# A change to a kernel

A Trainium2 kernel in Tile. Each change is traced through the code before it is run; then its result is given, and at the end why.

## The inputs

From the reference program:

~~~python
D_MODEL = 2048
BATCH = 1
SEQ = 256
DEPTH = 2
HEAD_DIM = 128
MIX_WIDTH = D_MODEL
A_HEADS = 4
A_NOPE = 128
A_ROPE = 64
A_V = 128
Q_LORA_RANK = 448
KV_LORA_RANK = 512
B_HEADS = 6
B_KV_HEADS = 2
B_GROUP = B_HEADS // B_KV_HEADS
GRID_W = 64
C_HEADS = 6
C_BRANCHES = ((128, 1), (512, 4), (2048, 16))
D_FF = 4 * D_MODEL
ROPE_THETA = 10000.0
Q_BLOCK = 128
EPS = 1e-6
NEG_INF = -1e30
IN_SIZES = (Q_LORA_RANK, KV_LORA_RANK, A_ROPE,
            B_HEADS * HEAD_DIM, B_KV_HEADS * HEAD_DIM, B_KV_HEADS * HEAD_DIM,
            C_HEADS * HEAD_DIM, C_HEADS * HEAD_DIM, C_HEADS * HEAD_DIM)
IN_WIDTH = sum(IN_SIZES)
OUT_SIZES = (A_HEADS * A_V, B_HEADS * HEAD_DIM, C_HEADS * HEAD_DIM)
kernel_name = "hymba_style_mla_gqa2d_dilated_encoder"
_drawn_inputs = setup_inputs
def setup_inputs(seed: int = 0) -> dict:
    key = jax.random.key(seed)
    ks = jax.random.split(key, 16)
    f32 = jnp.float32
    def nrm(k, shape, scale):
        return jax.random.normal(k, shape, f32) * scale
    def gain(k, shape):
        return 1.0 + 0.02 * jax.random.normal(k, shape, f32)
    return {
        "x": jax.random.normal(ks[0], (BATCH, SEQ, D_MODEL), f32),
        "ln1_g": gain(ks[1], (DEPTH, D_MODEL)),
        "w_in": nrm(ks[2], (DEPTH, D_MODEL, IN_WIDTH), D_MODEL ** -0.5),
        "g_q_a": gain(ks[3], (DEPTH, Q_LORA_RANK)),
        "w_uq": nrm(ks[4], (DEPTH, Q_LORA_RANK, A_HEADS * (A_NOPE + A_ROPE)), Q_LORA_RANK ** -0.5),
        "g_kv_a": gain(ks[5], (DEPTH, KV_LORA_RANK)),
        "w_ukv": nrm(ks[6], (DEPTH, KV_LORA_RANK, A_HEADS * (A_NOPE + A_V)), KV_LORA_RANK ** -0.5),
        "g_qn_b": gain(ks[7], (DEPTH, HEAD_DIM)),
        "g_kn_b": gain(ks[8], (DEPTH, HEAD_DIM)),
        "g_out": gain(ks[9], (DEPTH, MIX_WIDTH)),
        "w_out": nrm(ks[10], (DEPTH, MIX_WIDTH, D_MODEL), MIX_WIDTH ** -0.5),
        "ln2_g": gain(ks[11], (DEPTH, D_MODEL)),
        "w_ff1": nrm(ks[12], (DEPTH, D_MODEL, D_FF), D_MODEL ** -0.5),
        "w_ff2": nrm(ks[13], (DEPTH, D_FF, D_MODEL), D_FF ** -0.5),
        "ln_f_g": gain(ks[14], (D_MODEL,)),
    }
def setup_inputs(seed=0):
    import zlib
    import numpy as np
    out = dict(_drawn_inputs(seed))
    spreads = {}
    factors = {'g_q_a': 8.0,
     'g_kv_a': 4.593,
     'g_qn_b': 6.376,
     'g_kn_b': 6.73,
     'g_out': 2.99,
     'ln2_g': 3.117,
     'ln_f_g': 2.822}
    for name, (base, spread) in spreads.items():
        noise = np.random.default_rng([zlib.crc32(name.encode()), seed]).standard_normal(out[name].shape)
        drawn = base * np.exp(spread * noise) if base else spread * noise
        out[name] = __import__('jax').numpy.asarray(drawn.astype(out[name].dtype))
    for name, factor in factors.items():
        out[name] = (out[name] * factor).astype(out[name].dtype)
    return out
~~~

## The kernel

This version passes the check below. Parts that the changes do not touch are left out, as marked.

~~~python
import math
from collections import defaultdict
from contextlib import ExitStack
import concourse.bass as bass
import concourse.tile as tile
from concourse import mybir
from concourse.masks import make_identity
from concourse._compat import with_exitstack
F32 = mybir.dt.float32
F32R = mybir.dt.float32r
AF = mybir.ActivationFunctionType
ALU = mybir.AluOpType
AX = mybir.AxisListType
PSUM = bass.MemoryType.PSUM
P = 128
T = 256
D = 2048
KT = 16
DEPTH = 2
EPS = 1e-6
NG = 58
HL_BUFS = 5
RAW_BUFS = 3
WARM = 12
def split_chunks(n):
    return [n] if n <= 1024 else [n // 2, n // 2]
GROUP = {"s": 0, "a": 0, "b": 0, "u": 1, "v": 0, "c": 0, "o": 2, "p": 2, "w": 2, "f": 3, "g": 4}
NGROUP = 5
# ... lines 29 to 39 left out
    cols = {"ur": 1024, "o": 1280, "w": 1536}
    return [(n, cols.get(n, cols.get(n[0], 2048))) for n in names]
UNITS = layer_units()
POS = {n: i for i, (n, _) in enumerate(UNITS)}
# ... lines 44 to 53 left out
):
# ... lines 55 to 57 left out
    const = ctx.enter_context(tc.tile_pool(name="const", bufs=1))
    sb = ctx.enter_context(tc.tile_pool(name="sb", bufs=1))
    ps = ctx.enter_context(tc.tile_pool(name="ps", bufs=1, space=PSUM))
    uid = [0]
    def nm(s):
        uid[0] += 1
        return f"{s}_{uid[0]}"
    def ring(dt=F32):
        return sb.tile([P, 512], dt, tag="ring", name=nm("ring"), bufs=24)
    def hxt():
        return sb.tile([P, 512], F32R, tag="hx", name=nm("hx"), bufs=16)
    def t1k():
        return sb.tile([P, T], F32, tag="t", name=nm("t"), bufs=9)
    def z2():
        return sb.tile([P, 512], F32, tag="z2", name=nm("z2"), bufs=4)
    def stat(n):
        return sb.tile([P, n], F32, tag=f"st{n}", name=nm("st"), bufs=8)
    def accbank():
        return ps.tile([P, 512], F32, tag="acc", name=nm("acc"), bufs=4)
    def attbank():
        return ps.tile([P, 512], F32, tag="att", name=nm("att"), bufs=3)
# ... lines 79 to 97 left out
    def load_part(u, c0, c1):
        g, o, n = unit_src[u]
        if c0 == 0:
            raw_t[u] = sb.tile([P, 2048], F32, tag="raw", name=nm("raw"), bufs=RAW_BUFS)
        src = ws[g][o:o + P * n].rearrange("(p n) -> p n", n=n)
        sp.dma_start(out=raw_t[u][:, c0:c1], in_=src[:, c0:c1])
    def load_to(u):
        while loaded[0] < min(u, len(units)):
            load_part(loaded[0], 0, unit_src[loaded[0]][2])
            loaded[0] += 1
    def split_to(c):
        while splitted[0] < min(c, len(chunks)):
# ... lines 110 to 113 left out
            hi = sb.tile([P, 1024], F32R, tag="hi", name=nm("hi"), bufs=HL_BUFS)
            lo = sb.tile([P, 1024], F32R, tag="lo", name=nm("lo"), bufs=HL_BUFS)
# ... lines 116 to 121 left out
    ones = const.tile([P, P], F32, name="ones")
    pool.memset(ones, 1.0)
    small = ps.tile([P, 512], F32, name="small")
    for _ in range(WARM):
        pe.matmul(small[:, :P], ones, ones, start=True, stop=True)
    g_sb = const.tile([P, 2 * NG + 16], F32, name="g_sb")
    act.dma_start(out=g_sb, in_=gains)
    xt = [const.tile([P, 2 * T], F32, name=f"xt{g}") for g in range(8)]
    for g in range(8):
# ... lines 131 to 136 left out
    ident = const.tile([P, P], F32, name="ident")
    make_identity(nc, ident)
    nhalf = const.tile([P, 16], F32, name="nhalf")
    pool.memset(nhalf, -0.5)
    def xs(m):
        return xt[m // 2][:, (m % 2) * T:(m % 2 + 1) * T]
    def gcol(l, base, k):
        c = l * NG + base + k
        return g_sb[:, c:c + 1]
    G_LN1, G_LN2, G_OUT, G_QA, G_KVA, G_QN, G_KN = 0, 16, 32, 48, 52, 56, 57
    def scaled_split(dst, src, g):
        act.activation(out=dst[:, :T], in_=src, func=AF.Copy, scale=g)
        dve.scalar_tensor_tensor(out=dst[:, T:], in0=src, scalar=g, in1=dst[:, :T].bitcast(F32),
                                 op0=ALU.mult, op1=ALU.subtract)
    def new_acc():
        return sb.tile([P, T], F32, tag="sacc", name=nm("sacc"), bufs=3)
    def add_sq(acc, src, first, n=P):
        if first:
            pool.tensor_tensor(out=acc[:n], in0=src, in1=src, op=ALU.mult)
            return
        s = sb.tile([P, 512], F32, tag="sq", name=nm("sq"), bufs=2)
        pool.tensor_tensor(out=s[:n, :T], in0=src, in1=src, op=ALU.mult)
        pool.tensor_tensor(out=acc[:n], in0=acc[:n], in1=s[:n, :T], op=ALU.add)
    nsum = [0]
    def sums_tile():
        nsum[0] += 1
        c = 16 * (nsum[0] % 8)
        return small[:, c:c + 16]
    def token_sums(b, col, src):
        for tb in range(2):
            pe.matmul(b[:, col + tb:col + tb + 1], src[:, tb * P:(tb + 1) * P], ones[:, 0:1],
                      start=True, stop=True)
    def rsqrt_mean(sums, n, w):
        ms = stat(w)
        r = stat(w)
        dve.tensor_scalar(out=ms, in0=sums, scalar1=1.0 / n, scalar2=EPS, op0=ALU.mult, op1=ALU.add)
        pool.tensor_tensor(out=r, in0=ms, in1=nhalf[:, :w], op=ALU.pow)
        return r
    def bcast_diag(r):
        d = t1k()
        for i in range(2):
            dve.tensor_scalar(out=d[:, i * P:(i + 1) * P], in0=ident, scalar1=r[:, i:i + 1], scalar2=None,
                              op0=ALU.mult)
        return d
    def bcast_mm(d):
        b = small[:, T:]
        for i in range(2):
            pe.matmul(b[:, i * P:(i + 1) * P], ones, d[:, i * P:(i + 1) * P], start=True, stop=True)
        return b
    def bcast_copy(b):
        t = rb_tile()
        act.activation(out=t, in_=b, func=AF.Copy)
        return t
    def rb_tile():
        return sb.tile([P, T], F32, tag="rb", name=nm("rb"), bufs=3)
    def zevac(acc, dst):
        t = t1k()
        act.activation(out=t, in_=acc[:, T:], func=AF.Copy)
        dve.tensor_tensor(out=dst, in0=acc[:, :T], in1=t, op=ALU.add)
    def resid3(acc, m):
        t = t1k()
        act.activation(out=t, in_=acc[:, T:], func=AF.Copy)
        dve.tensor_tensor(out=xs(m), in0=acc[:, :T], in1=xs(m), op=ALU.add)
        pool.tensor_tensor(out=xs(m), in0=xs(m), in1=t, op=ALU.add)
    def resid(acc, m):
        dve.tensor_tensor(out=xs(m), in0=acc[:, :T], in1=xs(m), op=ALU.add)
        dve.tensor_tensor(out=xs(m), in0=acc[:, T:], in1=xs(m), op=ALU.add)
    sched = defaultdict(list)
    nslots = len(units)
# ... lines 206 to 208 left out
    def wtile(i, t, w=P):
        ids = unit_chunks[i]
        per = chunks[ids[0]][2] // w
        c = ids[t // per]
        o = (t % per) * w
        return hi_t[c][:, o:o + w], lo_t[c][:, o:o + w]
    def mm_tile(i, t0, srcs, acc):
        n = len(srcs)
        for k in range(n):
            h, lo = wtile(i, t0 + k)
            s = srcs[k]
            pe.matmul(acc, h, s, start=k == 0, stop=False)
            pe.matmul(acc[:, T:], lo, s[:, :T], start=False, stop=k == n - 1)
    def layer(l):
        base = l * per_layer
        st = layer_state[l]
        def at(name, pos, f, d=0):
            i = POS[name] if isinstance(name, str) else name
            sched[base + i + d, pos].append(f)
        def define(name, f, e):
            slot_pe[base + POS[name]], slot_ev[base + POS[name]] = f, e
        hx = st["hx"]
        def load_tables():
            st["ta"] = ring()
            act.dma_start(out=st["ta"], in_=tabs[0])
            st["tb"] = ring()
            act.dma_start(out=st["tb"], in_=tabs[1])
        def gain_tables():
            for k, gi in (("tbq", G_QN), ("tbk", G_KN)):
                t = ring()
                dve.tensor_scalar(out=t, in0=st["tb"], scalar1=gcol(l, gi, 0), scalar2=None, op0=ALU.mult)
                st[k] = t
        def rope32(z, tab):
            zc = z.rearrange("p (a t) -> p a t", t=T)
            t2 = z2()
            c = tab[:, 0:T].unsqueeze(1).to_broadcast([P, 2, T])
            s_ = tab[:, T:2 * T].unsqueeze(1).to_broadcast([P, 2, T])
            v2 = t2.rearrange("p (a t) -> p a t", t=T)
            for eng, d, s in ((dve, 96, 64), (pool, 0, 32), (pool, 32, 0), (pool, 64, 96)):
                eng.tensor_tensor(out=v2[d:d + 32], in0=zc[s:s + 32], in1=s_[s:s + 32], op=ALU.mult)
            pool.tensor_tensor(out=zc, in0=zc, in1=c, op=ALU.mult)
            return z, t2
        def rope_add(t1, t2):
            d = ring()
            dve.tensor_tensor(out=d, in0=t1, in1=t2, op=ALU.add)
            return d
        def gemm_acc(name, t0, srcs, acc=None):
            if acc is None:
                acc = accbank()
            mm_tile(base + POS[name], t0, srcs, acc)
            return acc
        at("s1", "post", load_tables)
        at("s3", "post", gain_tables)
        def a_ev(m, acc):
            st["z", m] = t1k()
            zevac(acc, st["z", m])
        def a_hi(m):
            z = st["z", m]
            d = ring(F32R)
            st.setdefault("cq" if m < 4 else "ckv", []).append(d)
            g = gcol(l, G_QA, m) if m < 4 else gcol(l, G_KVA, m - 4)
            act.activation(out=d[:, :T], in_=z, func=AF.Copy, scale=g)
        def a_lo(m):
            z = st["z", m]
            d = st["cq"][m] if m < 4 else st["ckv"][m - 4]
            g = gcol(l, G_QA, m) if m < 4 else gcol(l, G_KVA, m - 4)
            dve.scalar_tensor_tensor(out=d[:, T:], in0=z, scalar=g, in1=d[:, :T].bitcast(F32),
                                     op0=ALU.mult, op1=ALU.subtract)
            if m == 3:
                st["kr"] = sb.tile([P, T], F32, tag="kr", name=nm("kr"), bufs=1)
                dve.tensor_copy(out=st["kr"][64:128], in_=z[64:128])
        def a_sq(m):
            z = st["z", m]
            if m % 4 == 0:
                st["accq" if m < 4 else "acckv"] = new_acc()
            if m == 3:
                add_sq(st["accq"], z[0:64], False, 64)
            else:
                add_sq(st["accq" if m < 4 else "acckv"], z, m % 4 == 0)
        for m in range(8):
            for f in (a_hi, a_lo, a_sq):
                at("s3" if m < 4 else f"a{m}", "post", lambda f=f, m=m: f(m), 1)
        def mk_s(c):
            def f():
                if c == 0:
                    st["accs"] = [accbank() for _ in range(4)]
                for k in range(4):
                    s = hx[4 * c + k]
                    for m in range(4):
                        h, lo = wtile(base + POS[f"s{c}"], 4 * k + m)
                        a = st["accs"][m]
                        pe.matmul(a, h, s, start=c + k == 0, stop=False)
                        pe.matmul(a[:, T:], lo, s[:, :T], start=False, stop=c + k == 6)
            def e():
                if c == 3:
                    for m in range(4):
                        a_ev(m, st["accs"][m])
            define(f"s{c}", f, e)
        def mk_a(m):
            def f():
                st["acc"] = gemm_acc(f"a{m}", 0, hx, attbank() if m < 6 else None)
            define(f"a{m}", f, lambda: a_ev(m, st["acc"]))
        for m in range(4):
            mk_s(m)
            mk_a(4 + m)
        def sums(key, *srcs):
            def f():
                b = st["sum_" + key] = sums_tile()
                for i, s in enumerate(srcs):
                    token_sums(b, 2 * i, s())
            return f
        def diag(key):
            def f():
                st["diag"] = bcast_diag(st[key])
            return f
        def bmm():
            st["bc"] = bcast_mm(st["diag"])
        def bcp(key):
            def f():
                st[key] = bcast_copy(st["bc"])
            return f
        def r1_fin():
            r1 = st["r1"] = rsqrt_mean(st["sum_x"][:, 0:2], D, 2)
            st["r1sq"], st["r1h"] = stat(2), stat(2)
            dve.tensor_tensor(out=st["r1sq"], in0=r1, in1=r1, op=ALU.mult)
            dve.tensor_scalar(out=st["r1h"], in0=r1, scalar1=1.0 / math.sqrt(128), scalar2=None, op0=ALU.mult)
        at("a6", "ext", sums("x", lambda: st["accx"]))
        at("a7", "pre", r1_fin)
        at("a7", "post", diag("r1"))
        at("a7", "ext", bmm)
        at("b0", "pre", bcp("r1b"))
        def kpe():
            z, ta = st["kr"], st["ta"]
            k = ring()
            t1, t2 = t1k(), t1k()
            pool.tensor_tensor(out=t1[64:128], in0=z[64:128], in1=ta[64:128, 0:T], op=ALU.mult)
            dve.tensor_tensor(out=t2[64:96], in0=z[96:128], in1=ta[96:128, T:], op=ALU.mult)
            dve.tensor_tensor(out=t2[96:128], in0=z[64:96], in1=ta[64:96, T:], op=ALU.mult)
            dve.tensor_tensor(out=t1[64:128], in0=t1[64:128], in1=t2[64:128], op=ALU.add)
            dve.tensor_tensor(out=k[64:128, :T], in0=t1[64:128], in1=st["r1b"][64:128], op=ALU.mult)
            act.activation(out=k[0:64, :T], in_=k[64:128, :T], func=AF.Copy)
            st["kpe"] = k
        at("b0", "post", kpe)
        def rq_fin():
            b = st["sum_q"]
            t, r = stat(4), stat(4)
            dve.scalar_tensor_tensor(out=t[:, 0:2], in0=b[:, 0:2], scalar=1.0 / 448, in1=st["r1sq"],
                                     op0=ALU.mult, op1=ALU.mult)
            dve.scalar_tensor_tensor(out=t[:, 2:4], in0=b[:, 2:4], scalar=1.0 / 512, in1=st["r1sq"],
                                     op0=ALU.mult, op1=ALU.mult)
            dve.tensor_scalar(out=t, in0=t, scalar1=EPS, scalar2=None, op0=ALU.add)
            pool.tensor_tensor(out=r, in0=t, in1=nhalf[:, :4], op=ALU.pow)
            st["rq_r"] = r
        def rq_fin2():
            r = st["rq_r"]
            st["rqh"], st["rkv"] = stat(2), stat(2)
            dve.scalar_tensor_tensor(out=st["rqh"], in0=r[:, 0:2], scalar=1.0 / math.sqrt(192), in1=st["r1"],
                                     op0=ALU.mult, op1=ALU.mult)
            dve.tensor_tensor(out=st["rkv"], in0=r[:, 2:4], in1=st["r1"], op=ALU.mult)
        at("b0", "ext", sums("q", lambda: st["accq"], lambda: st["acckv"]))
        at("b1", "pre", rq_fin)
        at("b1", "post", rq_fin2)
        at("b1", "post", diag("rkv"))
        at("b1", "ext", bmm)
        at("un", "pre", bcp("rkvb"))
        def mk_b(m):
            def f():
                st["acc"] = gemm_acc(f"b{m}", 0, hx)
            def e():
                if m == 0:
                    st["bq"] = []
                    st["ssb"] = stat(16)
                if m % 2 == 0:
                    st["zb"] = z2()
                zevac(st["acc"], st["zb"][:, (m % 2) * T:(m % 2 + 1) * T])
            define(f"b{m}", f, e)
        for m in range(8):
            mk_b(m)
        def b_sq():
            s = st["sqb"] = sb.tile([P, 512], F32, tag="sq", name=nm("sq"), bufs=2)
            pool.tensor_tensor(out=s, in0=st["zb"], in1=st["zb"], op=ALU.mult)
        def b_rope(p):
            st["br", p] = rope32(st["zb"], st["tbq"] if p < 3 else st["tbk"])
        def b_rope2(p):
            st["bq"].append(rope_add(*st["br", p]))
        def b_sum_copy(p):
            dve.tensor_copy(out=st["ssb"][:, 4 * p:4 * p + 4], in_=st["sum_b"][:, 0:4])
        for p, name in enumerate(("un", "ur", "uk", "uv")):
            at(name, "pre", b_sq)
            at(name, "mid", lambda p=p: b_rope(p))
            at(name, "pre", lambda p=p: b_rope2(p), 2)
            at(name, "ext", sums("b", lambda: st["sqb"], lambda: st["sqb"][:, T:]))
            at(name, "pre", lambda p=p: b_sum_copy(p), 1)
        def rb_fin():
            ssv = st["ssb"].rearrange("p (h t) -> p h t", t=2)
            t, r = stat(16), stat(16)
            tv = t.rearrange("p (h t) -> p h t", t=2)
            r1sq = st["r1sq"].unsqueeze(1).to_broadcast([P, 8, 2])
            dve.scalar_tensor_tensor(out=tv, in0=ssv, scalar=1.0 / 128, in1=r1sq, op0=ALU.mult, op1=ALU.mult)
            dve.tensor_scalar(out=t, in0=t, scalar1=EPS, scalar2=None, op0=ALU.add)
            pool.tensor_tensor(out=r, in0=t, in1=nhalf[:, :16], op=ALU.pow)
            st["rb_r"] = r
        def rb_fin2():
            rv = st["rb_r"].rearrange("p (h t) -> p h t", t=2)
            r1 = st["r1"].unsqueeze(1)
            rs = st["rbh"] = stat(16)
            rsv = rs.rearrange("p (h t) -> p h t", t=2)
            dve.scalar_tensor_tensor(out=rsv[:, 0:6], in0=rv[:, 0:6], scalar=1.0 / math.sqrt(128),
                                     in1=r1.to_broadcast([P, 6, 2]), op0=ALU.mult, op1=ALU.mult)
            dve.tensor_tensor(out=rsv[:, 6:8], in0=rv[:, 6:8], in1=r1.to_broadcast([P, 2, 2]), op=ALU.mult)
            st["rk0"], st["rk1"] = rs[:, 12:14], rs[:, 14:16]
        def kb_scale(j):
            def f():
                b = bcast_copy(st["bc"])
                k = st["bq"][3][:, j * T:(j + 1) * T]
                pool.tensor_tensor(out=k, in0=k, in1=b, op=ALU.mult)
            return f
        at("v0", "pre", rb_fin)
        at("v0", "post", rb_fin2)
        for j in range(2):
            at(f"v{j}", "post", diag(f"rk{j}"))
            at(f"v{j}", "ext", bmm)
            at(f"v{j + 1}", "pre", kb_scale(j))
        def un_pe():
            st["accs"] = [gemm_acc("un", 4 * h, st["cq"]) for h in range(4)]
        def un_ev(j):
            d = ring()
            for k in range(2):
                zevac(st["accs"][2 * j + k], d[:, k * T:(k + 1) * T])
            st.setdefault("qn", []).append(d)
        def ur_pe():
            st["accs"] = [gemm_acc("ur", 4 * j, st["cq"]) for j in range(2)]
        def ur_ev():
            st["zr"] = z2()
            for k in range(2):
                zevac(st["accs"][k], st["zr"][:, k * T:(k + 1) * T])
        def ur_rope():
            st["qrr"] = rope32(st["zr"], st["ta"])
        def ur_rope2():
            st["qr"] = rope_add(*st["qrr"])
        def uk_pe():
            st["accs"] = [gemm_acc("uk", 4 * h, st["ckv"]) for h in range(4)]
        def uk_ev(j):
            d = ring()
            for k in range(2):
                s = d[:, k * T:(k + 1) * T]
                zevac(st["accs"][2 * j + k], s)
                pool.tensor_tensor(out=s, in0=s, in1=st["rkvb"], op=ALU.mult)
            st.setdefault("kn", []).append(d)
        def v_mm(name, srcs, k0, kt):
            for k in range(4):
                h, lo = wtile(base + POS[name], k, 512)
                s = srcs[k0 + k]
                first, last = k0 + k == 0, k0 + k == kt - 1
                for tb in range(2):
                    a = st["accv"][tb]
                    sh = s[:, tb * P:(tb + 1) * P]
                    sl = s[:, T + tb * P:T + (tb + 1) * P]
                    pe.matmul(a, sh, h, start=first, stop=False)
                    pe.matmul(a, sh, lo, start=False, stop=False)
                    pe.matmul(a, sl, h, start=False, stop=last)
        def v_ev(scale):
            vs = [ring(), ring()]
            for tb in range(2):
                act.activation(out=vs[tb], in_=st["accv"][tb], func=AF.Copy, scale=scale[:, tb:tb + 1])
            return vs
        def uv_pe():
            st["accv"] = [accbank(), accbank()]
            v_mm("uv", st["ckv"], 0, 4)
        def uv_ev():
            st["va"] = v_ev(st["rkv"])
        define("un", un_pe, lambda: un_ev(1))
        at("un", "post", lambda: un_ev(0))
        define("ur", ur_pe, ur_ev)
        define("uk", uk_pe, lambda: uk_ev(1))
        at("uk", "post", lambda: uk_ev(0))
        define("uv", uv_pe, uv_ev)
        at("b5", "mid", ur_rope)
        at("b6", "pre", ur_rope2)
        def mk_v(k):
            def f():
                if k % 4 == 0:
                    st["accv"] = [accbank(), accbank()]
                v_mm(f"v{k}", hx, (k % 4) * 4, 16)
            def e():
                if k % 4 == 3:
                    st.setdefault("v", []).append(v_ev(st["r1"]))
            define(f"v{k}", f, e)
        for k in range(8):
            mk_v(k)
        def c_tables():
            src = ring()
            act.dma_start(out=src, in_=tabs[2])
            st["tc"] = src
            st["mask"] = ring()
            act.dma_start(out=st["mask"], in_=tabs[3])
        def c_tables2():
            st["cc"], st["sc"] = ring(), ring()
            for t, o in ((st["cc"], 0), (st["sc"], T)):
                src = st["tc"][:, o:o + T]
                dve.tensor_copy(out=t[:, :T], in_=src)
                dve.tensor_tensor(out=t[:, T:], in0=src, in1=st["r1b"], op=ALU.mult)
        at("uv", "post", c_tables)
        at("v2", "post", c_tables2)
        def mk_c(m):
            def f():
                st["acc"] = gemm_acc(f"c{m}", 0, hx)
            def e():
                if m == 0:
                    st["cqk"] = []
                if m % 2 == 0:
                    st["zc"] = z2()
                zevac(st["acc"], st["zc"][:, (m % 2) * T:(m % 2 + 1) * T])
            define(f"c{m}", f, e)
        def c_rope():
            z = st["zc"]
            t2 = z2()
            for eng, d, s in ((dve, 0, 64), (pool, 64, 0)):
                eng.tensor_tensor(out=t2[d:d + 64], in0=z[s:s + 64], in1=st["sc"][s:s + 64], op=ALU.mult)
            pool.tensor_tensor(out=z, in0=z, in1=st["cc"], op=ALU.mult)
            st["crr"] = z, t2
        def c_rope2():
            st["cqk"].append(rope_add(*st["crr"]))
        for m in range(12):
            mk_c(m)
        for h in range(6):
            at(POS["c0"] + 2 * h + 2, "pre", c_rope)
            at(POS["c0"] + 2 * h + 2, "post", c_rope2)
        def s_mm(g, h, hs):
            b = hs["s"] = attbank()
            for tb in range(2):
                o = b[:, tb * T:(tb + 1) * T]
                ts_ = slice(tb * P, (tb + 1) * P)
                if g == "A":
                    c0 = (h % 2) * T
                    q = st["qn"][h // 2][:, c0:c0 + T]
                    k = st["kn"][h // 2][:, c0:c0 + T]
                    r0 = (h % 2) * 64
                    qr = st["qr"][r0:r0 + 64, (h // 2) * T:(h // 2 + 1) * T]
                    kr = st["kpe"][r0:r0 + 64, :T]
                    pe.matmul(o, q[:, ts_], k, start=True, stop=False)
                    pe.matmul(o, qr[:, ts_], kr, start=False, stop=True)
                elif g == "B":
                    q = st["bq"][h // 2][:, (h % 2) * T:(h % 2 + 1) * T]
                    k = st["bq"][3][:, (h // 3) * T:(h // 3 + 1) * T]
                    pe.matmul(o, q[:, ts_], k, start=True, stop=True)
                else:
                    qk = st["cqk"][h]
                    pe.matmul(o, qk[:, ts_], qk[:, T:], start=True, stop=True)
        def s_max(g, h, hs):
            p = hs["p"] = sb.tile([P, 512], F32, tag="pp", name=nm("p"), bufs=3)
            b = hs["s"]
            mx, nb = stat(2), stat(2)
            pv, bv = p.rearrange("p (a t) -> p a t", t=T), b.rearrange("p (a t) -> p a t", t=T)
            if g == "C":
                for tb in range(2):
                    dve.scalar_tensor_tensor(out=pv[:, tb], in0=bv[:, tb], scalar=st["r1h"][:, tb:tb + 1],
                                             in1=st["mask"][:, tb * T:(tb + 1) * T], op0=ALU.mult, op1=ALU.add)
                dve.tensor_reduce(out=mx, in_=pv, axis=AX.X, op=ALU.max)
                dve.tensor_scalar(out=nb, in0=mx, scalar1=-1.0, scalar2=None, op0=ALU.mult)
                hs["sc"], hs["src"] = None, p
            else:
                sc = st["rqh"] if g == "A" else st["rbh"][:, 2 * h:2 * h + 2]
                dve.tensor_reduce(out=mx, in_=bv, axis=AX.X, op=ALU.max)
                dve.scalar_tensor_tensor(out=nb, in0=mx, scalar=-1.0, in1=sc, op0=ALU.mult, op1=ALU.mult)
                hs["sc"], hs["src"] = sc, b
            hs["nb"] = nb
        def s_exp(hs):
            den = hs["den"] = stat(2)
            sc = hs["sc"]
            for tb in range(2):
                act.activation(out=hs["p"][:, tb * T:(tb + 1) * T], in_=hs["src"][:, tb * T:(tb + 1) * T],
                               func=AF.Exp, bias=hs["nb"][:, tb:tb + 1],
                               scale=1.0 if sc is None else sc[:, tb:tb + 1], accum_out=den[:, tb:tb + 1])
        def s_norm(hs):
            rec = stat(2)
            dve.reciprocal(out=rec, in_=hs["den"])
            for tb in range(2):
                o = hs["p"][:, tb * T:(tb + 1) * T]
                dve.tensor_scalar(out=o, in0=o, scalar1=rec[:, tb:tb + 1], scalar2=None, op0=ALU.mult)
        def transp(hs):
            b = hs["tb"] = attbank()
            p = hs["p"]
            for kb in range(2):
                for tb in range(2):
                    pe.transpose(b[:, kb * T + tb * P:kb * T + (tb + 1) * P],
                                 p[:, tb * T + kb * P:tb * T + (kb + 1) * P], ident)
        def t_copy(hs):
            t = hs["pt"] = sb.tile([P, 512], F32, tag="pp", name=nm("pt"), bufs=3)
            act.activation(out=t, in_=hs["tb"], func=AF.Copy)
        def pv_mm(g, h, hs):
            b = hs["pv"] = attbank()
            for kb in range(2):
                if g == "A":
                    v = st["va"][kb][:, h * P:(h + 1) * P]
                elif g == "B":
                    v = st["v"][0][kb][:, (h // 3) * P:(h // 3 + 1) * P]
                else:
                    c = 2 + h
                    v = st["v"][c // 4][kb][:, (c % 4) * P:(c % 4 + 1) * P]
                pe.matmul(b[:, :T], v, hs["pt"][:, kb * T:(kb + 1) * T], start=kb == 0, stop=kb == 1)
        def o_ev(g, h, hs):
            o = sb.tile([P, T], F32, tag="o", name=nm("o"), bufs=6)
            act.activation(out=o, in_=hs["pv"][:, :T], func=AF.Copy)
            if h == 0:
                st["o" + g] = []
                st["acc" + g] = new_acc()
            add_sq(st["acc" + g], o, h == 0)
            st["o" + g].append(o)
        heads = [("A", h, POS["b7"] + h) for h in range(4)]
        heads += [("B", h, POS["v2"] + h) for h in range(6)]
        heads += [("C", h, POS["c2"] + 2 * h) for h in range(6)]
        for (g, h, s) in heads:
            hs = {}
            at(s + 2, "ext", lambda g=g, h=h, hs=hs: pv_mm(g, h, hs))
            at(s + 1, "ext", lambda hs=hs: transp(hs))
            at(s, "ext", lambda g=g, h=h, hs=hs: s_mm(g, h, hs))
            at(s + 3, "pre", lambda g=g, h=h, hs=hs: o_ev(g, h, hs))
            at(s + 2, "pre", lambda hs=hs: t_copy(hs))
            at(s + 1, "pre", lambda g=g, h=h, hs=hs: s_max(g, h, hs))
            at(s + 1, "mid", lambda hs=hs: s_exp(hs))
            at(s + 1, "mid", lambda hs=hs: s_norm(hs))
        def grp_fin(g, n):
            st["r" + g] = rsqrt_mean(st["sum_" + g][:, 0:2], n, 2)
        def grp_mix(g, h, kt):
            o = st["o" + g][h]
            dve.scalar_tensor_tensor(out=o, in0=o, scalar=gcol(l, G_OUT, kt), in1=st["rb" + g], op0=ALU.mult,
                                     op1=ALU.mult)
            d = ring(F32R)
            act.activation(out=d[:, :T], in_=o, func=AF.Copy)
            pool.tensor_tensor(out=d[:, T:], in0=o, in1=d[:, :T].bitcast(F32), op=ALU.subtract)
            st.setdefault("mixed", {})[kt] = d
        for (g, name, n, k0, per) in (("A", "v4", 4, 0, 2), ("B", "c2", 6, 4, 2), ("C", "o3", 6, 10, 2)):
            s = POS[name]
            at(s, "ext", sums(g, lambda g=g: st["acc" + g]))
            at(s + 1, "pre", lambda g=g, n=n: grp_fin(g, n * P))
            at(s + 1, "post", diag("r" + g))
            at(s + 1, "ext", bmm)
            at(s + 2, "pre", bcp("rb" + g))
            for h in range(n):
                at(s + 2 + h // per, "post", lambda g=g, h=h, kt=k0 + h: grp_mix(g, h, kt))
        def x_hi(m, nst, gbase, nl):
            if gbase is None:
                return
            d = hxt()
            act.activation(out=d[:, :T], in_=xs(m), func=AF.Copy, scale=gcol(nl, gbase, m))
            nst["hx"].append(d)
        def x_lo(m, nst, gbase, nl):
            if gbase is None:
                return
            d = nst["hx"][m if gbase == G_LN1 else X2_ORDER.index(m)]
            dve.scalar_tensor_tensor(out=d[:, T:], in0=xs(m), scalar=gcol(nl, gbase, m),
                                     in1=d[:, :T].bitcast(F32), op0=ALU.mult, op1=ALU.subtract)
        def x_sq(m, first, nst, gbase):
            if first:
                nst["accx"] = new_acc()
            s = nst["accx"] if first else sb.tile([P, 512], F32, tag="sq", name=nm("sq"), bufs=2)
            act.activation(out=s[:, :T], in_=xs(m), func=AF.Square)
            if not first:
                pool.tensor_tensor(out=nst["accx"], in0=nst["accx"], in1=s[:, :T], op=ALU.add)
            if gbase is None:
                c = DEPTH * NG + m
                dve.tensor_scalar(out=xs(m), in0=xs(m), scalar1=g_sb[:, c:c + 1], scalar2=None, op0=ALU.mult)
        def next_x(name, ms, first, nst, gbase, nl):
            if name is None:
                for m in ms:
                    x_hi(m, nst, gbase, nl)
                for m in ms:
                    x_lo(m, nst, gbase, nl)
                for m in ms:
                    x_sq(m, False, nst, gbase)
                return
            for m in ms:
                at(name, "post", lambda m=m: x_hi(m, nst, gbase, nl), 1)
                at(name, "post", lambda m=m: x_lo(m, nst, gbase, nl), 1)
                at(name, "post", lambda m=m: x_sq(m, first, nst, gbase), 1)
        st2 = {"hx": []}
        def mk_o(m):
            def f():
                st["acc"] = gemm_acc(f"o{m}", 0, [st["mixed"][k] for k in range(10)])
            define(f"o{m}", f, lambda: resid(st["acc"], m))
        def mk_p(m):
            def f():
                st["acc"] = gemm_acc(f"p{m}", 0, [st["mixed"][k] for k in range(16)])
            define(f"p{m}", f, lambda: resid3(st["acc"], m))
            next_x(f"p{m}", [m], m == 8, st2, G_LN2, l)
        def mk_w(j):
            def f():
                st["accs"] = [gemm_acc(f"w{j}", 6 * k, [st["mixed"][10 + c] for c in range(6)]) for k in range(2)]
            def e():
                for k in range(2):
                    (resid if j == 3 else resid3)(st["accs"][k], 2 * j + k)
                if j == 3:
                    next_x(None, [6, 7], False, st2, G_LN2, l)
            define(f"w{j}", f, e)
            if j < 3:
                next_x(f"w{j}", [2 * j, 2 * j + 1], False, st2, G_LN2, l)
        for m in range(8):
            mk_o(m)
# ... lines 708 to 711 left out
        def mk_f(i):
            m = i % 16
            def f():
                st2["acc", m] = gemm_acc(f"f{i}", 0, st2["hx"])
            def ev():
                acc = st2.pop(("acc", m))
                if m == 0:
                    st2["u"] = []
                z = t1k()
                zevac(acc, z)
                dve.scalar_tensor_tensor(out=z, in0=z, scalar=0.0, in1=st2["r2b"], op0=ALU.max, op1=ALU.mult)
                d = ring(F32R)
                act.activation(out=d[:, :T], in_=z, func=AF.Square)
                pool.tensor_tensor(out=z, in0=z, in1=z, op=ALU.mult)
                dve.tensor_tensor(out=d[:, T:], in0=z, in1=d[:, :T].bitcast(F32), op=ALU.subtract)
                st2["u"].append(d)
            if i < 2:
                define(f"f{i}", f, lambda: None)
                at("f2", "post", ev)
            else:
                define(f"f{i}", f, ev)
        def r2_sum():
            st2["sum"] = sums_tile()
            token_sums(st2["sum"], 0, st2["accx"])
        def r2_fin():
            st["r2"] = rsqrt_mean(st2["sum"][:, 0:2], D, 2)
        def r2_cp():
            st2["r2b"] = bcast_copy(st["bc"])
        at("f0", "ext", r2_sum)
        at("f1", "pre", r2_fin)
        at("f1", "post", diag("r2"))
        at("f1", "ext", bmm)
        at("f2", "pre", r2_cp)
        def mk_g(i):
            q, m = divmod(i, 16)
            def f():
                st["acc"] = gemm_acc(f"g{i}", 0, st2["u"])
            nxt = (layer_state[l + 1], G_LN1, l + 1) if l + 1 < DEPTH else (final_state, None, None)
            def e():
                resid(st["acc"], m)
                if i == 63:
                    next_x(None, [m], False, *nxt)
            define(f"g{i}", f, e)
            if 48 <= i < 63:
                next_x(f"g{i}", [m], m == 0, *nxt)
# ... lines 757 to 772 left out
    def run(i, pos):
        for f in sched.pop((i, pos), ()):
            f()
# ... lines 776 to 794 left out
        eng = pool if j >= 6 else dve
        eng.tensor_tensor(out=vv, in0=vv, in1=rfb.unsqueeze(1).to_broadcast([P, 2, T]), op=ALU.mult)
        q = act if j % 2 else sp
        q.dma_start(out=out[j], in_=xt[j])
def _tables():
    import numpy as np
    def inv(dim):
        e = -np.arange(0, dim, 2, dtype=np.float32) / np.float32(dim)
        return np.power(10000.0, e.astype(np.float64)).astype(np.float32)
    pos = np.arange(T, dtype=np.float32)
    row = np.repeat(np.arange(T // 64, dtype=np.float32), 64)
    col = np.tile(np.arange(64, dtype=np.float32), T // 64)
    p = np.arange(P)
    def cs(ang, second):
        a = ang.astype(np.float64)
        s = np.sin(a)
        s[second] = -s[second]
        return np.concatenate([np.cos(a), s], axis=1).astype(np.float32)
    i64 = inv(64)[p % 32][:, None]
    ta = cs(i64 * pos[None, :], p % 64 >= 32)
    tb = cs(i64 * np.where((p < 64)[:, None], row[None, :], col[None, :]).astype(np.float32), p % 64 >= 32)
# ... lines 816 to 828 left out
    def mcols(w, starts, kt):
        blk = [w[:, s:s + P].reshape(kt, P, P).transpose(1, 0, 2).reshape(P, kt * P) for s in starts]
        return np.concatenate(blk, axis=1)
    def put_in(g, a):
        parts[g].append(np.ascontiguousarray(a).reshape(-1))
# ... lines 834 to 847 left out
            def put(a, g=l * NGROUP + GROUP[kind]):
                put_in(g, a)
# ... lines 850 to 880 left out
def _gains(inp):
    import numpy as np
    cols = []
    for l in range(DEPTH):
        cols += [inp["ln1_g"][l].reshape(16, P).T, inp["ln2_g"][l].reshape(16, P).T,
                 inp["g_out"][l].reshape(16, P).T]
        qa = inp["g_q_a"][l]
        cols.append(np.concatenate([qa, np.zeros(64, qa.dtype)]).reshape(4, P).T)
        cols.append(inp["g_kv_a"][l].reshape(4, P).T)
        cols += [inp["g_qn_b"][l].reshape(P, 1), inp["g_kn_b"][l].reshape(P, 1)]
    cols.append(inp["ln_f_g"].reshape(16, P).T)
    return np.ascontiguousarray(np.concatenate(cols, axis=1))
def kernel(**inputs):
# ... lines 894 to 906 left out
    a = {n: nc.dram_tensor(f"in_{n}_dram", v.shape, mybir.dt.from_np(v.dtype), kind="ExternalInput").ap()
         for n, v in arrays.items()}
    o = nc.dram_tensor("out_0_dram", (8, P, 2 * T), F32, kind="ExternalOutput").ap()
# ... lines 910 to 916 left out
~~~

## The check

Each version is built for the chip and then run in the instruction-level simulator with its race detector on. The run must end, and the outputs must be finite and agree with the reference within bounds. A version can fail by a data race, a semaphore race, a deadlock, NaN or inf, wrong values, a read of memory that it has not written, or a refusal by the build. The simulator fills memory that was never written with NaN and refuses most reads of bytes that still belong to an earlier tile. Tile gives a tile its slot at its first write; tiles of one tag take their slots in the order in which the code first writes them, while other ready work may be reordered; a deadlock over slots is found when the kernel is built.

## Change 1, to the kernel above

~~~diff
--- before.py
+++ after.py
@@ -249,9 +249,13 @@
             pool.tensor_tensor(out=zc, in0=zc, in1=c, op=ALU.mult)
             return z, t2
         def rope_add(t1, t2):
-            d = ring()
-            dve.tensor_tensor(out=d, in0=t1, in1=t2, op=ALU.add)
-            return d
+            dve.tensor_tensor(out=t1, in0=t1, in1=t2, op=ALU.add)
+            return t1
+        def split_tile(z, eng):
+            hi, lo = ring(F32R), ring(F32R)
+            act.activation(out=hi, in_=z, func=AF.Copy)
+            eng.tensor_tensor(out=lo, in0=z, in1=hi.bitcast(F32), op=ALU.subtract)
+            return hi, lo
         def gemm_acc(name, t0, srcs, acc=None):
             if acc is None:
                 acc = accbank()
@@ -339,14 +343,16 @@
         at("b0", "pre", bcp("r1b"))
         def kpe():
             z, ta = st["kr"], st["ta"]
-            k = ring()
+            k = ring(F32R)
             t1, t2 = t1k(), t1k()
             pool.tensor_tensor(out=t1[64:128], in0=z[64:128], in1=ta[64:128, 0:T], op=ALU.mult)
             dve.tensor_tensor(out=t2[64:96], in0=z[96:128], in1=ta[96:128, T:], op=ALU.mult)
             dve.tensor_tensor(out=t2[96:128], in0=z[64:96], in1=ta[64:96, T:], op=ALU.mult)
             dve.tensor_tensor(out=t1[64:128], in0=t1[64:128], in1=t2[64:128], op=ALU.add)
-            dve.tensor_tensor(out=k[64:128, :T], in0=t1[64:128], in1=st["r1b"][64:128], op=ALU.mult)
-            act.activation(out=k[0:64, :T], in_=k[64:128, :T], func=AF.Copy)
+            dve.tensor_tensor(out=t1[64:128], in0=t1[64:128], in1=st["r1b"][64:128], op=ALU.mult)
+            dve.tensor_copy(out=t1[0:64], in_=t1[64:128])
+            act.activation(out=k[:, :T], in_=t1, func=AF.Copy)
+            dve.tensor_tensor(out=k[:, T:], in0=t1, in1=k[:, :T].bitcast(F32), op=ALU.subtract)
             st["kpe"] = k
         at("b0", "post", kpe)
         def rq_fin():
@@ -390,7 +396,11 @@
         def b_rope(p):
             st["br", p] = rope32(st["zb"], st["tbq"] if p < 3 else st["tbk"])
         def b_rope2(p):
-            st["bq"].append(rope_add(*st["br", p]))
+            z = rope_add(*st["br", p])
+            if p < 3:
+                st["bq"].append(split_tile(z, pool))
+            else:
+                st["zk"] = z
         def b_sum_copy(p):
             dve.tensor_copy(out=st["ssb"][:, 4 * p:4 * p + 4], in_=st["sum_b"][:, 0:4])
         for p, name in enumerate(("un", "ur", "uk", "uv")):
@@ -420,8 +430,10 @@
         def kb_scale(j):
             def f():
                 b = bcast_copy(st["bc"])
-                k = st["bq"][3][:, j * T:(j + 1) * T]
-                pool.tensor_tensor(out=k, in0=k, in1=b, op=ALU.mult)
+                k = st["zk"][:, j * T:(j + 1) * T]
+                dve.tensor_tensor(out=k, in0=k, in1=b, op=ALU.mult)
+                if j == 1:
+                    st["bq"].append(split_tile(st["zk"], dve))
             return f
         at("v0", "pre", rb_fin)
         at("v0", "post", rb_fin2)
@@ -432,10 +444,11 @@
         def un_pe():
             st["accs"] = [gemm_acc("un", 4 * h, st["cq"]) for h in range(4)]
         def un_ev(j):
-            d = ring()
+            d = st["zq", j] = z2()
             for k in range(2):
                 zevac(st["accs"][2 * j + k], d[:, k * T:(k + 1) * T])
-            st.setdefault("qn", []).append(d)
+        def un_split(j):
+            st.setdefault("qn", []).append(split_tile(st["zq", j], pool))
         def ur_pe():
             st["accs"] = [gemm_acc("ur", 4 * j, st["cq"]) for j in range(2)]
         def ur_ev():
@@ -445,16 +458,17 @@
         def ur_rope():
             st["qrr"] = rope32(st["zr"], st["ta"])
         def ur_rope2():
-            st["qr"] = rope_add(*st["qrr"])
+            st["qr"] = split_tile(rope_add(*st["qrr"]), dve)
         def uk_pe():
             st["accs"] = [gemm_acc("uk", 4 * h, st["ckv"]) for h in range(4)]
         def uk_ev(j):
-            d = ring()
+            d = st["zq", j] = z2()
             for k in range(2):
                 s = d[:, k * T:(k + 1) * T]
                 zevac(st["accs"][2 * j + k], s)
                 pool.tensor_tensor(out=s, in0=s, in1=st["rkvb"], op=ALU.mult)
-            st.setdefault("kn", []).append(d)
+        def uk_split(j):
+            st.setdefault("kn", []).append(split_tile(st["zq", j], pool))
         def v_mm(name, srcs, k0, kt):
             for k in range(4):
                 h, lo = wtile(base + POS[name], k, 512)
@@ -468,9 +482,12 @@
                     pe.matmul(a, sh, lo, start=False, stop=False)
                     pe.matmul(a, sl, h, start=False, stop=last)
         def v_ev(scale):
-            vs = [ring(), ring()]
+            vs = [(ring(F32R), ring(F32R)) for _ in range(2)]
             for tb in range(2):
-                act.activation(out=vs[tb], in_=st["accv"][tb], func=AF.Copy, scale=scale[:, tb:tb + 1])
+                act.activation(out=vs[tb][0], in_=st["accv"][tb], func=AF.Copy, scale=scale[:, tb:tb + 1])
+            for tb in range(2):
+                dve.scalar_tensor_tensor(out=vs[tb][1], in0=st["accv"][tb], scalar=scale[:, tb:tb + 1],
+                                         in1=vs[tb][0].bitcast(F32), op0=ALU.mult, op1=ALU.subtract)
             return vs
         def uv_pe():
             st["accv"] = [accbank(), accbank()]
@@ -479,6 +496,9 @@
             st["va"] = v_ev(st["rkv"])
         define("un", un_pe, lambda: un_ev(1))
         at("un", "post", lambda: un_ev(0))
+        for j in range(2):
+            at("b2", "mid", lambda j=j: un_split(j))
+            at("b6", "mid", lambda j=j: uk_split(j))
         define("ur", ur_pe, ur_ev)
         define("uk", uk_pe, lambda: uk_ev(1))
         at("uk", "post", lambda: uk_ev(0))
@@ -528,35 +548,41 @@
             pool.tensor_tensor(out=z, in0=z, in1=st["cc"], op=ALU.mult)
             st["crr"] = z, t2
         def c_rope2():
-            st["cqk"].append(rope_add(*st["crr"]))
+            st["crr"] = rope_add(*st["crr"])
+        def c_rope3():
+            st["cqk"].append(split_tile(st["crr"], dve))
         for m in range(12):
             mk_c(m)
         for h in range(6):
             at(POS["c0"] + 2 * h + 2, "pre", c_rope)
-            at(POS["c0"] + 2 * h + 2, "post", c_rope2)
+            at(POS["c0"] + 2 * h + 2, "mid", c_rope2)
+            at(POS["c0"] + 2 * h + 2, "post", c_rope3)
+        def mm3(o, a, b, asl, bsl, start, stop):
+            pe.matmul(o, a[0][asl], b[0][bsl], start=start, stop=False)
+            pe.matmul(o, a[0][asl], b[1][bsl], start=False, stop=False)
+            pe.matmul(o, a[1][asl], b[0][bsl], start=False, stop=stop)
         def s_mm(g, h, hs):
             b = hs["s"] = attbank()
+            every = slice(None)
             for tb in range(2):
                 o = b[:, tb * T:(tb + 1) * T]
-                ts_ = slice(tb * P, (tb + 1) * P)
+                def cols(c0, n=P):
+                    return slice(c0, c0 + n)
                 if g == "A":
                     c0 = (h % 2) * T
-                    q = st["qn"][h // 2][:, c0:c0 + T]
-                    k = st["kn"][h // 2][:, c0:c0 + T]
-                    r0 = (h % 2) * 64
-                    qr = st["qr"][r0:r0 + 64, (h // 2) * T:(h // 2 + 1) * T]
-                    kr = st["kpe"][r0:r0 + 64, :T]
-                    pe.matmul(o, q[:, ts_], k, start=True, stop=False)
-                    pe.matmul(o, qr[:, ts_], kr, start=False, stop=True)
+                    r = slice((h % 2) * 64, (h % 2) * 64 + 64)
+                    kp = st["kpe"]
+                    mm3(o, st["qn"][h // 2], st["kn"][h // 2], (every, cols(c0 + tb * P)), (every, cols(c0, T)),
+                        True, False)
+                    mm3(o, st["qr"], (kp[:, :T], kp[:, T:]), (r, cols((h // 2) * T + tb * P)), (r, cols(0, T)),
+                        False, True)
                 elif g == "B":
-                    q = st["bq"][h // 2][:, (h % 2) * T:(h % 2 + 1) * T]
-                    k = st["bq"][3][:, (h // 3) * T:(h // 3 + 1) * T]
-                    pe.matmul(o, q[:, ts_], k, start=True, stop=True)
+                    mm3(o, st["bq"][h // 2], st["bq"][3], (every, cols((h % 2) * T + tb * P)),
+                        (every, cols((h // 3) * T, T)), True, True)
                 else:
-                    qk = st["cqk"][h]
-                    pe.matmul(o, qk[:, ts_], qk[:, T:], start=True, stop=True)
+                    mm3(o, st["cqk"][h], st["cqk"][h], (every, cols(tb * P)), (every, cols(T, T)), True, True)
         def s_max(g, h, hs):
-            p = hs["p"] = sb.tile([P, 512], F32, tag="pp", name=nm("p"), bufs=3)
+            p = hs["p"] = sb.tile([P, 512], F32, tag="pp", name=nm("p"), bufs=5)
             b = hs["s"]
             mx, nb = stat(2), stat(2)
             pv, bv = p.rearrange("p (a t) -> p a t", t=T), b.rearrange("p (a t) -> p a t", t=T)
@@ -594,19 +620,21 @@
                     pe.transpose(b[:, kb * T + tb * P:kb * T + (tb + 1) * P],
                                  p[:, tb * T + kb * P:tb * T + (kb + 1) * P], ident)
         def t_copy(hs):
-            t = hs["pt"] = sb.tile([P, 512], F32, tag="pp", name=nm("pt"), bufs=3)
-            act.activation(out=t, in_=hs["tb"], func=AF.Copy)
+            hi, lo = hs["pt"] = [sb.tile([P, 512], F32R, tag="pp", name=nm("pt"), bufs=5) for _ in range(2)]
+            act.activation(out=hi, in_=hs["tb"], func=AF.Copy)
+            dve.tensor_tensor(out=lo, in0=hs["tb"], in1=hi.bitcast(F32), op=ALU.subtract)
         def pv_mm(g, h, hs):
             b = hs["pv"] = attbank()
+            every = slice(None)
             for kb in range(2):
                 if g == "A":
-                    v = st["va"][kb][:, h * P:(h + 1) * P]
+                    v, c = st["va"][kb], h
                 elif g == "B":
-                    v = st["v"][0][kb][:, (h // 3) * P:(h // 3 + 1) * P]
+                    v, c = st["v"][0][kb], h // 3
                 else:
-                    c = 2 + h
-                    v = st["v"][c // 4][kb][:, (c % 4) * P:(c % 4 + 1) * P]
-                pe.matmul(b[:, :T], v, hs["pt"][:, kb * T:(kb + 1) * T], start=kb == 0, stop=kb == 1)
+                    v, c = st["v"][(2 + h) // 4][kb], (2 + h) % 4
+                mm3(b[:, :T], v, hs["pt"], (every, slice(c * P, (c + 1) * P)), (every, slice(kb * T, (kb + 1) * T)),
+                    kb == 0, kb == 1)
         def o_ev(g, h, hs):
             o = sb.tile([P, T], F32, tag="o", name=nm("o"), bufs=6)
             act.activation(out=o, in_=hs["pv"][:, :T], func=AF.Copy)
~~~

### Trace

1. Hunks in diff order.
 - `rope_add`: adds in place into `t1` (tag z2) and takes no ring tile. `split_tile`: new, two F32R ring tiles.
 - `kpe`: `k` becomes F32R; its hi goes in columns 0..255 and its lo in 256..511; `t1` now fills all 128 partitions.
 - `b_rope2`, `kb_scale`: `bq` holds (hi, lo) pairs; `zk` is new.
 - `un_ev`, `uk_ev`: write z2 tiles `st["zq", j]`; `un_split` runs at b2 mid, `uk_split` at b6 mid.
 - `ur_rope2`: splits on `dve`.
 - `v_ev`: four ring tiles instead of two, with a second read of the `accv` banks.
 - `c_rope2` moves to mid; `c_rope3` splits at post.
 - `mm3`, `s_mm`, `pv_mm`: three F32R matmuls for each fp32 one.
 - `pp` goes from 3 to 5 buffers; `t_copy` writes two tiles.

2. Slot order. `layer_units` is left out. The printed reads imply b0 b1 un b2 b3 ur b4 b5 uk b6 b7 uv v0..v7 c0..c11 o0...: `b_sq` at un, ur, uk, uv reads pairs of `b` units, and A head 0 at `POS["b7"]` reads `va`, made at uv, two slots later at v0 ext. The slot runner is left out too. That mid precedes post is suggested by the names, not printed.

3. Ring, 24 slots: does any point hold more?
 - After `gain_tables`: ta, tbq, tbk = 3. With `cq` 4, `ckv` 4 and kpe 1 it is 12.
 - b2 mid adds `qn`, 4 tiles: 16. b3 pre adds bq0, 2: 18.
 - The ur matmuls are the last readers of `cq`: 14. b5 pre adds bq1: 16. `ur_rope` at b5 mid is the last reader of ta, and the rope at uk mid of tbq: 14.
 - b6 pre adds `qr`: 16. b6 mid adds `kn`, 4: 20. b7 pre adds bq2: 22.
 - At uv, tbk and `ckv` end: 17. `va` adds 4 and tc and mask add 2: 23.

4. Ring, the later part. By v2 pre the four A score products (b7, uv, v0, v1) have ended `qn`, `kn`, `qr` and kpe, 11 tiles: 12. bq3 adds 2: 14. `cc` and `sc` replace tc: 15. The first `v` group adds 4 (19), and `va` ends at v3 ext: 15. After v7, with bq gone, the second `v` group in and mixed 0..3 made, it is 3 + 8 + 4 = 15. At c6: mask, cc, sc 3, `v` 8, mixed 10 and one `cqk` pair 2 = 23. Head C1 at c6 ext is the last reader of the first `v` group. Then mixed reaches 16 with `v` and the tables gone. The peak is 23 of 24.

5. z2, 4 slots: do the longer lives and the new `zq` tiles lock it?
 - un: zb0, its rope's t2, zq0, zq1 = 4. b2 mid splits both `zq`, so b2's new `zb` fits.
 - b3 pre ends zb0 and t2. Then come zb1, t2, zr and zb2 = 4 by b4. b5 pre ends two; `ur_rope` adds its t2: 3; the rope at uk mid adds another: 4.
 - `uk_ev(0)` then asks for a fifth tile while zr and its t2 are held until `ur_rope2` at b6 pre, which is later in the code. This count exceeds 4 in code order.

6. Does that excess become a cycle? `ur_rope2` reads `zr` and its t2, both older z2 tiles, written by earlier work. Its split takes two ring tiles that are next in ring order, since `uk_ev` now writes no ring tile; 14 are held, so slots exist. It needs nothing from `uk_ev`, the uk accumulators or b6. It is therefore ready work that may be scheduled ahead of the blocked `dve` write, and it frees two slots: exactly zq0 and zq1. The waiting evacuation holds only `t` tiles and acc banks, which `ur_rope2` does not use. Later, `uk_split` frees `zq`, and b7 pre frees zb2 and its t2. In the c units the load is zc and t2: 2. No cycle.

7. `pp`, 5 slots. In one pre phase `t_copy(h)` writes 2 and `s_max(h+1)` writes 1. The older `p` was read by `transp` one slot before, and `pv_mm` ends hi and lo at that slot's ext. The peak is 3.

8. Space grows by 2 × 2048 bytes. Bytes per partition: raw 24576, hi and lo 40960, ring 49152, hx 32768, t 9216, z2 8192, stats 1024, sacc 3072, sq 4096, rb 3072, kr 1024, pp 10240, o 6144, ones and ident 1024, gains 544, xt 16384, nhalf 64: 211552. The Trainium skill's SBUF page leaves about 208 KiB (212992) usable. The printed tiles fit with about 1,200 to spare; left-out lines could hold more.

9. New names and first writes. `zk` is set by `b_rope2(3)` at v1 pre, registered before `kb_scale(0)` in that phase; j = 1 follows at v2 pre and appends index 3 after pairs 0, 1, 2. Head B0 reads it at v2 ext. `un_split` at b2 mid uses un's `zq` before `uk_ev` replaces the keys. `kn` at b6 mid precedes b7 ext. In `kpe`, `t1[64:128]` is scaled and then copied to `t1[0:64]`, so all rows of hi and lo are written; odd heads use rows 64..127 of both operands.

10. PSUM groups. In `s_mm` each half ends its group before the next half's start. The start clears the bank's bits, not its data, per the Trainium skill's PSUM page, and half 0 is never accumulated again. For A, the chain is start on the first of six matmuls and stop on the sixth; for `pv_mm`, start at kb 0 and stop at kb 1. `t_copy` and `v_ev` read one bank from `act` and `dve`, but `lo` depends on `hi`, so the reads are ordered. Each `dve` op there has one PSUM input.

11. Operands. Both sides of every `mm3` are F32R, each tile written as F32R by `act`, `dve` or `pool`. `pool` reads only SBUF splits. The new `dve` operations use equal start partitions for their two SBUF inputs. Hi·hi + hi·lo + lo·hi drops only lo·lo, so values stay close. `cqk` keeps q in columns 0..255 and k from 256.

12. Weighing. The riskiest new access is `uk_ev`'s z2 write; it closes on `st["qr"] = split_tile(rope_add(*st["qrr"]), dve)`, which is ready without it. The tight ring peaks at 23 of 24. What remains is the unseen slot runner and the narrow space margin. The forecast is a pass.

Verdict before the run: it passes the check (chance of passing: 82 in 100).

### Result

The version deadlocked.

~~~text
DeadlockException: Deadlock detected!
Tile z2_236_1179 (needed by I-1182, InstTensorTensor from kernel.py::195) is waiting for a slot of tag 'z2' of pool 'sb' (bufs=4); all of that tag's slots are held by z2_207_1015, z2_213_1064, z2_221_1112, z2_233_1169.
Tile acc_242_1201 (needed by I-1202, InstMatmult from kernel.py::220) is waiting for a slot of tag 'acc' of pool 'ps' (bufs=4); all of that tag's slots are held by acc_225_1125, acc_226_1134, acc_227_1143, acc_228_1152.
Tile raw_247_1244 (needed by I-1245, InstDMACopy from kernel.py::103) is waiting for a slot of tag 'raw' of pool 'sb' (bufs=3); all of that tag's slots are held by raw_206_1013, raw_220_1110, raw_232_1167.
If the tiles on a line above must be live at the same time, raise bufs= for their tag or give some of them another tag.
  line 939, in kernel: with tile.TileContext(nc) as tc:
~~~

## Trying a fix

Line 1 has an InstTensorTensor, likely `zevac`'s, waiting for z2_236. Recounted, the four z2 holders are zr, zb2, the t2 of `ur_rope` and the t2 of uk's `b_rope`, which fit z2_207, 213, 221 and 233. z2_236 is then `uk_ev(0)`'s `st["zq", j] = z2()`; the change moved it there from a ring tile. zr and its t2 end only in `ur_rope2` at b6 pre, later in the code. Step 6 lets that work overtake; the run shows it did not, likely because its add waits behind the blocked evacuation on `dve`. The acc line (225 to 228, uk's banks) and the raw line follow from the stall. A repair must end two z2 tiles in code order before `uk_ev`. Running `ur_rope2` at uk pre does; a fifth buffer makes step 8's total 213600, above the page's about 208 KiB.

~~~diff
--- before.py
+++ after.py
@@ -505,5 +505,5 @@
         define("uv", uv_pe, uv_ev)
         at("b5", "mid", ur_rope)
-        at("b6", "pre", ur_rope2)
+        at("uk", "pre", ur_rope2)
         def mk_v(k):
             def f():
~~~

After b5 mid z2 holds zr, zb2 and one t2. The moved add and split leave zb2; uk then adds its t2, zq0 and zq1: 4. `uk_split` at b6 mid precedes the next zb. The qr pair enters ring one slot earlier, at 17 of 24, and the later peak stays 23. No bytes are added. The unseen slot runner and the about 1,200 spare bytes remain the risks; a pass is likely. Chance of passing: 83 in 100.

The patched version passed the check.

The run confirms that placing `ur_rope2` at `uk` "pre" lets the build order the program and that the outputs hold; the patched version was not run on a chip. It cures the fault for the check and undoes nothing of the change. It gives up one unit of the slack between `ur_rope` at `b5` "mid" and its `rope_add`. A fifth buffer would also be too few by the count in code order: `zq0` and `zq1` on top of the four holders make six. "Must" was too strict: giving the `zq` tiles slots of another tag, if one had room, would also take them off `z2`. By the same count `uk` "mid" would also do. Why the ready add did not overtake stays unproven.

## Why change 1 failed

The rule that decides the case is a count in code order: the tiles of a tag that are live at a first write, the new one included, must fit `bufs` unless work written later is in fact brought forward. That ready work may be reordered is a permission, and here no later work freed a slot. Before the change `uk_ev` wrote `ring()` tiles, so `z2` held at most 4 at that point.

On a chip. The build stops while the instructions are being ordered, so no program exists and nothing reaches a chip.

The trace in hindsight. Step 5 reached the right count: "This count exceeds 4 in code order". Step 6 then closed it with "It is therefore ready work that may be scheduled ahead of the blocked `dve` write", which turned a permission into a promise. Nothing printed says that `rope_add`, a `dve` instruction written after the stuck one, must overtake. Step 12 repeated the assumption, naming this very write as the riskiest access.

The evidence was at hand: `at("b6", "pre", ur_rope2)` against `uk_ev` in unit `uk`, with `bufs=4`. The removed line `d = ring()` showed that this tile had been in the 24-slot tag before. Step 5's count for `un` holds: four tiles, with `un_split` at `b2` "mid" ahead of that unit's `zb`. Step 8's byte sum recounts correctly and was not the obstacle. The patched version moves one registration and adds no byte.

To carry over. When a change moves a tile to another tag, count that tag's live tiles in code order at each new first write. If the count exceeds `bufs` and the freeing read is written later, do not close the suspicion on the hope that the scheduler brings that read forward.
